# A change to a kernel

A Trainium2 kernel in raw Bass. Each change is traced through the code before it is run; then its result is given, and at the end why.

## The inputs

From the reference program:

~~~python
D_MODEL = 1024
BATCH = 1
SEQ = 256
DEPTH = 2
GRID_W = 64
CTX_LEN = 256
HEAD_DIM = 64
D_CONV = 512
CONV_K = 31
NA_HEADS = 8
NA_MAX_ROWS = 8
NA_COLS = 16
WA_HEADS = 8
WA_KV_HEADS = 2
WA_WINDOW = 128
WA_BLOCK = 128
ROPE_BASE = 10000.0
EPS = 1e-6
D_NA = NA_HEADS * HEAD_DIM
D_WA = WA_HEADS * HEAD_DIM
D_WA_KV = WA_KV_HEADS * HEAD_DIM
SPLIT_SIZES = (2 * D_CONV, D_CONV, D_NA, D_NA, D_NA, D_NA, D_WA, D_WA_KV, D_WA_KV, D_WA, 3 * D_MODEL)
D_IN = sum(SPLIT_SIZES)
SPLIT_POINTS = tuple(int(v) for v in np.cumsum(SPLIT_SIZES)[:-1])
SPLIT_STARTS = (0,) + SPLIT_POINTS
NSA_HEADS = 8
NSA_GROUPS = 2
CMP_BLOCK = 32
CMP_STRIDE = 16
CMP_HIDDEN = 256
SEL_BLOCK = 64
SEL_TOPK = 8
NSA_WINDOW = 512
SWA_HEADS = 8
SWA_GROUPS = 2
SWA_WINDOW = 128
FOX_HEADS = 8
FOX_GATE_BIAS = 3.0
Q_BLOCK = 128
REL_BUCKETS = 32
REL_MAX_DIST = 128
D_FF = 2816
N_BRANCH = 3
LN_EPS = 1e-5
DN_ALPHA = (2 * DEPTH) ** 0.25
DN_BETA = (8 * DEPTH) ** -0.25
W_A = NSA_HEADS * HEAD_DIM
def setup_inputs(seed=0):
    out = dict(first_inputs(seed))
    for name, value in second_inputs(seed + 1).items():
        if name != "x":
            out[name + "_2"] = value
    return out
def setup_inputs(seed=0):
    import zlib
    import numpy as np
    out = dict(_drawn_inputs(seed))
    spreads = {}
    factors = {'ctx': 3.548,
     'norm_g': 8.0,
     'b_ada': 5.718,
     'conv_b': 8.0,
     'cln_g': 8.0,
     'cln_b': 8.0,
     'na_q_norm': 8.0,
     'na_k_norm': 8.0,
     'na_rpb': 8.0,
     'wa_q_norm': 8.0,
     'wa_k_norm': 8.0,
     'wa_sink': 8.0,
     'cmp_pe_k_2': 8.0,
     'cmp_pe_v_2': 7.578,
     'cmp_k_w1_2': 3.358,
     'cmp_k_w2_2': 3.446,
     'swa_sinks_2': 8.0,
     'fox_b_f_2': 64.0,
     'b_gate_2': 64.0}
    for name, (base, spread) in spreads.items():
        noise = np.random.default_rng([zlib.crc32(name.encode()), seed]).standard_normal(out[name].shape)
        drawn = base * np.exp(spread * noise) if base else spread * noise
        out[name] = jnp.asarray(drawn.astype(out[name].dtype))
    for name, factor in factors.items():
        out[name] = (out[name] * factor).astype(out[name].dtype)
    return out
~~~

## The kernel

This version passes the check below. Parts that the changes do not touch are left out, as marked.

~~~python
from contextlib import ExitStack
import numpy as np
import concourse.bass as bass
from concourse import mybir
F32 = mybir.dt.float32
F32R = mybir.dt.float32r
ALU = mybir.AluOpType
ACT = mybir.ActivationFunctionType
AX = mybir.AxisListType
P = 128
D = 1024
KT = D // P
S = 256
# ... lines 14 to 22 left out
CB = 16
# ... lines 24 to 38 left out
ADA_CHUNKS = 12
ADA_FIRST = 8
# ... lines 41 to 54 left out
    at, out = 0, {}
# ... lines 56 to 67 left out
VECS, N_VEC = _columns([
# ... lines 69 to 76 left out
        self.sem, self.n = sem, 0
def build(nc, wstream, xT, ctxT, cT, consts, vecs, rpb, rel, out):
    ctx = ExitStack()
    with ctx:
        names = {}
        def sb(name, shape, dt=F32, stack=ctx, side="left"):
            names[name] = names.get(name, 0) + 1
            if names[name] > 1:
                name = f"{name}_{names[name]}"
            return stack.enter_context(nc.sbuf_tensor(name, shape, dt, side=side))
        def count(name):
            return Count(ctx.enter_context(nc.semaphore(name)))
        ring = sb("ring", [P, RING, CB * P])
        w_hi = sb("w_hi", [P, 2, CB * P], F32R)
# ... lines 91 to 98 stand in the diff
        vec = sb("vec", [P, DEPTH, N_VEC])
        psum = ctx.enter_context(nc.psum_tensor("psum", [P, 4096], F32))
        def const(name, rows=P):
            a, b = CONSTS[name]
            return cst[0:rows, a:b]
        def par(layer, name):
            a, b = VECS[name]
            return vec[:, layer, a:b]
        landed = [count("landed_even"), count("landed_odd")]
        hi_done = count("hi_done")
        split_done = count("split_done")
        chunk_done = count("chunk_done")
        acc_free = count("acc_free")
        loaded = count("loaded")
        step = count("step")
# ... lines 114 to 119 stand in the diff
        tile_done = count("tile_done")
        updated = count("updated")
        centred = count("centred")
        squared = count("squared")
        rooted = count("rooted")
        scaled_x = count("scaled_x")
        affine = count("affine")
        upper = count("upper")
        lower = count("lower")
# ... lines 129 to 144 left out
        g0 = [0]
# ... lines 146 to 152 left out
        def round_next(act, i, s):
            c = g0[0] + s + 1
            act.wait_ge(landed[c % 2].sem, 16 * (c // 2 + i + 1))
            if c > 1 or not isinstance(i, int) or i:
                act.wait_ge(chunk_done.sem, c - 1 + 2 * i)
            for half in range(2):
                round_half(act, c, i, half)
        def round_half(act, c, i, half):
            h = slice(half * HALF, (half + 1) * HALF)
            act.activation(w_hi[:, c % 2, h], ring[:, (c + 2 * i) % RING, h], ACT.Copy).then_inc(hi_done.sem, 1)
# ... lines 163 to 166 left out
        def rest_half(dve, c, i, half):
            h = slice(half * HALF, (half + 1) * HALF)
            dve.wait_ge(hi_done.sem, 2 * c + 1 + half + 4 * i)
            dve.tensor_tensor(w_lo[:, c % 2, h], ring[:, (c + 2 * i) % RING, h],
                              w_hi[:, c % 2, h].bitcast(F32), ALU.subtract).then_inc(split_done.sem, 1)
# ... lines 172 to 189 left out
        def acc(s, n, at=0):
            a = 2048 * ((g0[0] + s) % 2) + at
            return psum[:, a:a + n]
        def pe_half(pe, i, s, half):
            pe.wait_ge(split_done.sem, 2 * (g0[0] + s) + 1 + half + 4 * i)
        def pe_acc(pe, i, s):
            c = g0[0] + s
            if c > 1 or not isinstance(i, int) or i:
                pe.wait_ge(acc_free.sem, c - 1 + 2 * i)
        def three(pe, o, w_cols, c, hi, lo, first, last):
            pe.matmul(o, w_hi[:, c, w_cols], hi, start=first, stop=False)
            pe.matmul(o, w_hi[:, c, w_cols], lo, start=False, stop=False)
            return pe.matmul(o, w_lo[:, c, w_cols], hi, start=False, stop=last)
        def pe_columns(pe, i, s, hi, lo, tok, kt=KT, before=None, out=None, half_read=None):
            if out is None:
                pe_acc(pe, i, s)
                out = acc(s, CB // kt * tok)
            c = (g0[0] + s) % 2
            for m in range(CB // kt):
                for k in range(kt):
                    n = m * kt + k
                    if n % (CB // 2) == 0:
                        pe_half(pe, i, s, 2 * n // CB)
                    if before and m == 0:
                        before(k)
                    mm = three(pe, out[:, m * tok:m * tok + tok], slice(n * P, n * P + P), c, hi(k), lo(k), k == 0,
# ... lines 216 to 221 stand in the diff
            pe_half(pe, 0, 0, 1)
            for k in range(KT):
                before(k)
                for m in range(2):
                    mm = three(pe, acc(0, tok, m * 512), slice((m * KT + k) * P, (m * KT + k + 1) * P), g0[0] % 2,
                               hi(k), lo(k), k == 0, k == KT - 1)
            mm.then_inc(chunk_done.sem, 1)
        def pe_rows(pe, i, s, tok, cols):
            pe_acc(pe, i, s)
            c = (g0[0] + s) % 2
            for t in range(tok // P):
                for k in range(KT):
                    if t == 0 and k % (KT // 2) == 0:
                        pe_half(pe, i, s, 2 * k // KT)
                    o = acc(s, cols, t * 256)
                    w = slice(k * 256, k * 256 + cols)
                    hi, lo = x_hi[:, k, t * P:t * P + P], x_lo[:, k, t * P:t * P + P]
                    pe.matmul(o, hi, w_hi[:, c, w], start=k == 0, stop=False)
                    pe.matmul(o, lo, w_hi[:, c, w], start=False, stop=False)
                    mm = pe.matmul(o, hi, w_lo[:, c, w], start=False, stop=k == KT - 1)
            mm.then_inc(chunk_done.sem, 1)
        def pe_stacked(pe, i, s, o, both, first, last):
            c = (g0[0] + s) % 2
            for k in range(KT):
                if k % (KT // 2) == 0:
                    pe_half(pe, i, s, 2 * k // KT)
# ... lines 248 to 250 left out
            mm.then_inc(chunk_done.sem, 1)
# ... lines 252 to 255 left out
        def start_stage(c_in):
            with nc.Block() as block:
# ... lines 258 to 264 left out
                def _(act):
                    act.dma_start(c_in[:], cT).then_inc(loaded.sem, 16)
                    act.wait_ge(landed[0].sem, 16)
                    for half in range(2):
                        h = slice(half * HALF, (half + 1) * HALF)
                        act.activation(w_hi[:, 0, h], ring[:, 0, h], ACT.Copy).then_inc(hi_done.sem, 1)
                    act.wait_ge(loaded.sem, 16)
                    act.activation(c_in[:], c_in[:], ACT.Silu).then_inc(step.sem, 1)
# ... lines 273 to 290 left out
        def modulation(dve, o, b_ada, at, turned_to, m0):
# ... lines 292 to 296 left out
            dve.wait_ge(modulated.sem, m0 + 1)
            dve.tensor_tensor(o, v[:, :, 2:4], o, ALU.add).then_inc(modulated.sem, 1)
# ... lines 299 to 303 left out
        def mod_stage(mod, rows, tables):
            r0, lb, t0, m0 = rooted.n, loaded.n, rows_turned.n, modulated.n
            with nc.Block() as block:
                @block.sync
                def _(sp):
                    sp.wait_ge(read.sem, read.n + 2)
# ... lines 310 to 312 left out
                def _(pe):
                    turn_rows(pe, rows, 2 * KT, 0)
                    pe.matmul(psum[0:2 * HEADS, 2048:2048 + 511], tables[0][:], tables[1][:], start=True, stop=True
                              ).then_inc(read.sem, 1)
                @block.scalar
                def _(act):
                    inverse_root(act, psum[:, 1024:1024 + 2 * S], rs[:], eps_col, r0)
                    act.wait_ge(read.sem, read.n + 1)
                    act.activation(tables[2][:], psum[0:2 * HEADS, 2048:2048 + 511], ACT.Copy).then_inc(read.sem, 1)
# ... lines 322 to 334 left out
        def ada_stage(rows, scratch, tables):
# ... lines 336 to 339 left out
            with nc.Block() as block:
# ... lines 341 to 373 left out
                def _(act):
                    act.preload_act_table_set("natural_log")
                    for j in range(n):
                        i, s = j // 2, j % 2
                        round_next(act, i, s)
                        act.wait_ge(chunk_done.sem, g0[0] + s + 1 + 2 * i)
# ... lines 380 to 396 left out
        def inverse_root(act, mean_square, rs, eps, done):
            act.activation(rs, mean_square, ACT.Ln, bias=eps).then_inc(rooted.sem, 1)
            act.wait_ge(rooted.sem, done + 1)
# ... lines 400 to 403 left out
        def model_norm(mod, scales, scratch):
            m0, u0, l0, s0 = mixed.n, upper.n, lower.n, scaled_x.n
            def act_steps(act):
                for k in range(KT):
# ... lines 408 to 411 left out
                    o.then_inc(mixed.sem, 1)
                round_next(act, 0, 0)
            def pool_steps(pool):
                for k in range(KT):
                    pool.wait_ge(mixed.sem, m0 + k + 1)
                    pool.tensor_copy(x_hi[:, k, :], scratch(k)).then_inc(upper.sem, 1)
            def dve_steps(dve):
                for n in range(KT + 3):
# ... lines 420 to 422 left out
                    if k >= 0:
                        dve.wait_ge(upper.sem, u0 + k + 1)
                        dve.tensor_tensor(x_lo[:, k, :], scratch(k), x_hi[:, k, :].bitcast(F32), ALU.subtract
                                          ).then_inc(lower.sem, 1)
# ... lines 427 to 429 left out
            n = Norm(None, act_steps, dve_steps, lambda pe, k: pe.wait_ge(lower.sem, l0 + k + 1))
            n.pool = pool_steps
            return n
        class Moments:
# ... lines 434 to 452 left out
            def act(self, act, c):
                act.preload_act_table_set("natural_log")
                if self.more:
                    act.wait_ge(landed[c % 2].sem, 16 * (c // 2 + 1))
                    act.wait_ge(chunk_done.sem, c - 1)
# ... lines 458 to 471 left out
        def layer_norm(layer, which):
            gains, biases = par(layer, f"ln{which}_g"), par(layer, f"ln{which}_b")
            r0, s0, u0, l0 = rooted.n, scaled_x.n, upper.n, lower.n
# ... lines 475 to 477 left out
            def act_steps(act):
# ... lines 479 to 482 left out
                for k in range(KT):
                    act.wait_ge(lower.sem, l0 + k + 1)
                    act.activation(src(k), src(k), ACT.Identity, bias=biases[:, k:k + 1]).then_inc(affine.sem, 1)
            def dve_steps(dve):
                dve.wait_ge(rooted.sem, r0)
                for n in range(KT + 2):
# ... lines 489 to 492 left out
                    if 0 <= k < KT:
                        dve.wait_ge(upper.sem, u0 + k + 1)
                        dve.scalar_tensor_tensor(out=x_lo[:, k, 0:S], in0=src(k), scalar=biases[:, k:k + 1],
                                                 in1=x_hi[:, k, 0:S].bitcast(F32), op0=ALU.add, op1=ALU.subtract
                                                 ).then_inc(lower.sem, 1)
# ... lines 498 to 500 left out
            return Norm(None, act_steps, dve_steps, lambda pe, k: pe.wait_ge(lower.sem, l0 + k + 1))
# ... lines 502 to 514 left out
        class Attention:
# ... lines 516 to 589 left out
            def dve(self, dve, t):
# ... lines 591 to 625 left out
                if 0 <= v < self.U:
                    n, gate = self.steps[v]["n"], self.steps[v].get("gate")
# ... lines 628 to 634 left out
                if v in self.ends and self.halves:
                    pair = self.steps[v]["pair"]
                    hi, lo = self.dst(pair)
# ... lines 638 to 645 left out
            def act_turned(self, act, t):
                v = t - self.LAG_T
                if 0 <= v < self.U:
# ... lines 649 to 654 left out
                    act.activation(self.probT[0:w, v % self.TURNS, :, 0:n],
                                   psum[0:w, at:at + wide].rearrange("p (h k) -> p h k", h=2)[:, :, 0:n],
                                   ACT.Copy).then_inc(turned_sb.sem, 1)
            def act_exp(self, act, t):
# ... lines 659 to 672 left out
                if self.halves and v in self.ends:
                    pair = self.steps[v]["pair"]
                    hi, _lo = self.dst(pair)
                    act.wait_ge(summed.sem, self.at(summed, v))
                    act.activation(hi, self.out(pair)[:, 0:hi.shape[1]], ACT.Copy).then_inc(taken_hi.sem, 1)
        def attention_buffers(st, keys, turned_at=None, side="left"):
# ... lines 679 to 681 left out
        def merge_stage(layer, branches, y, sg, prod, op_hi, op_lo, tok, take_out, halves):
# ... lines 683 to 691 left out
            if later:
                first, gates = 2, ADA_CHUNKS - ADA_FIRST
# ... lines 694 to 705 left out
            u0, l0, m0, a0, w0 = upper.n, lower.n, mixed.n, added.n, gpart.n
# ... lines 707 to 754 left out
            with nc.Block() as block:
# ... lines 756 to 892 left out
                def _(dve):
# ... lines 894 to 898 left out
                    for j, (kind, b, i) in enumerate(seq):
# ... lines 900 to 918 left out
                        if kind == "gate":
# ... lines 920 to 923 left out
                            dve.tensor_tensor(branches[b][:, m, 0:tok], branches[b][:, m, 0:tok], prod[:, m, 0:tok],
                                              ALU.mult).then_inc(mixed.sem, 1)
                        if (kind, i) == ("merge", 0):
                            for h in range(2):
                                m = slice(2 * h, 2 * h + 2)
                                dve.wait_ge(upper.sem, u0 + per_branch * b + h + 1)
                                dve.tensor_tensor(op_lo[:, m, 0:tok], branches[b][:, m, 0:tok],
                                                  op_hi[:, m, 0:tok].bitcast(F32), ALU.subtract
                                                  ).then_inc(lower.sem, 1)
                        if kind == "proj":
# ... lines 934 to 936 left out
                            dve.wait_ge(chunk_done.sem, g0[0] + j + 1)
                            if b:
                                dve.wait_ge(mixed.sem, m0 + 2 * b + 2)
# ... lines 940 to 948 left out
                            for piece in range(2 if b else 0):
# ... lines 950 to 955 left out
                                dve.tensor_tensor(dest, dest, prod[:, m, 0:tok], ALU.add).then_inc(added.sem, 1)
# ... lines 957 to 1008 left out
        def block1(layer):
            tok = 2 * S if layer == 0 else S
            sets = tok // S
            with ExitStack() as st:
# ... lines 1013 to 1040 left out
                with ExitStack() as st2:
# ... lines 1042 to 1047 left out
                    def take_out(dve, j, i, out):
                        dve.wait_ge(chunk_done.sem, g0[0] + j + 1)
# ... lines 1050 to 1062 left out
        def glu_stage(layer, cpad, glu_gate, tok, norm, na_bias):
# ... lines 1064 to 1068 left out
            with nc.Block() as block:
# ... lines 1070 to 1080 left out
                def _(pe):
                    hi, lo = model_operand(tok)
# ... lines 1083 to 1099 left out
                def _(act):
                    norm.act(act)
                    for j in range(n):
                        if j:
                            round_next(act, j // 2, j % 2)
                        act.wait_ge(chunk_done.sem, g0[0] + j + 1)
# ... lines 1106 to 1122 left out
                def _(dve):
                    norm.dve(dve)
                    for j in range(n):
                        if j:
                            rest_next(dve, j // 2, j % 2)
                        if j >= 2:
                            m = slice(2 * j - 4, 2 * j - 2)
                            dve.wait_ge(acc_free.sem, g0[0] + j + 1)
                            for w in range(sets):
                                v = cpad[:, m, w, PAD:PAD + S]
                                dve.tensor_tensor(v, v, glu_gate[:, m, w * S:w * S + S], ALU.mult
                                                  ).then_inc(read.sem, 1)
# ... lines 1135 to 1174 left out
        def qkv_stage(layer, tok, conv, nq, nk, nv, wq, wk, wv, tmp, st):
# ... lines 1176 to 1195 left out
            with nc.Block() as block:
# ... lines 1197 to 1228 left out
                def _(act):
                    for j, (gain, t, o) in enumerate(plan):
                        round_next(act, j // 2, j % 2)
                        act.wait_ge(chunk_done.sem, g0[0] + j + 1)
                        if gain is None:
                            a = acc(j % 2, 1024).rearrange("p (t c) -> p t c", t=4)[:, :, 0:o.shape[2]]
                            act.activation(o, a, ACT.Copy).then_inc(acc_free.sem, 1)
                        else:
                            a = acc(j % 2, 2 * t).rearrange("p (m t) -> p m t", m=2)
                            act.wait_ge(read.sem, d0 + 4)
# ... lines 1239 to 1250 left out
                def _(dve):
                    first = VECS["na_q"][0]
                    for a in (0, 2):
                        dve.tensor_scalar(gains[:, a:a + 1], vec[:, layer, first + a:first + a + 1], DH ** -0.5,
                                          None, ALU.mult).then_inc(read.sem, 1)
                        dve.tensor_copy(gains[:, a + 1:a + 2], vec[:, layer, first + a + 1:first + a + 2]
                                        ).then_inc(read.sem, 1)
# ... lines 1258 to 1269 left out
                def _(pool):
                    def norm(e):
# ... lines 1272 to 1280 left out
                    def finish(e):
# ... lines 1282 to 1285 left out
                        pool.tensor_tensor(q, q, sines[:], ALU.add).then_inc(finished.sem, 1)
# ... lines 1287 to 1309 left out
        def steps_of(tok, q, k, group, vals, bias, sink, pair0):
            steps = []
            for pair in range(4):
                for tile in range(tok // P):
                    h = (2 * pair, 2 * pair + 1)
                    first = 0 if tile < 2 else S
# ... lines 1316 to 1324 left out
        def attend_both(layer, tok, conv, nq, nk, nv, na_bias, wq, wk, wv):
            with ExitStack() as st:
# ... lines 1327 to 1332 left out
                a = Attention(near + window, lambda pair: (nq, wq)[pair // 4][:, pair % 4, 0:tok],
                              attention_buffers(st, 2 * S))
                with nc.Block() as block:
# ... lines 1336 to 1340 left out
                    def _(dve):
                        cuts = [len(conv.order) - conv.LATER + round(conv.LATER * t / a.U) for t in range(a.U + 1)]
# ... lines 1343 to 1346 left out
                    @block.scalar
                    def _(act):
                        for t in range(a.length):
                            a.act_turned(act, t)
                            a.act_exp(act, t)
        for layer in range(DEPTH):
            block1(layer)
        rel_bias = sb("rel_bias", [P, 2 * HEADS, 256])
        cmp_bias = sb("cmp_bias", [P, HEADS, 2, NC_CMP])
        class RelBias:
            BANKS = (1, 2, 3, 5, 6, 7)
            def __init__(self):
                self.lb, self.f0, self.m0, self.b = loaded.n, parted.n, mixed.n, step.n
                loaded.n += 32
                parted.n += 2
                mixed.n += HEADS
                step.n += 1
            def bank(self, k):
                at = 512 * self.BANKS[k % 6]
                return psum[:, at:at + 512]
            def sync(self, sp):
                for h in (0, HEADS):
                    sp.dma_start(rel_bias[:, h:h + HEADS, :], bass.AP(
                        table.tensor, h * 511, [[1, P], [511, HEADS], [1, 256]])).then_inc(loaded.sem, 16)
            def pe(self, pe, part):
                pe.wait_ge(loaded.sem, self.lb + 32)
                for k in (range(6), range(6, 8))[part]:
                    if part:
                        pe.wait_ge(mixed.sem, self.m0 + k - 5)
                    mm = pe.matmul(self.bank(k), const("flip"), rel_bias[:, 2 * k:2 * k + 2, :], start=True, stop=True)
                mm.then_inc(parted.sem, 1)
            def dve(self, dve, part):
                dve.wait_ge(parted.sem, self.f0 + part + 1)
                for k in (range(6), range(6, 8))[part]:
                    dve.tensor_tensor(rel_bias[:, 2 * k:2 * k + 2, :], self.bank(k).rearrange("p (h k) -> p h k", h=2),
                                      const("causal" if k < 4 else "causal_band").unsqueeze(1).to_broadcast(
                                          [P, 2, 256]), ALU.add).then_inc(mixed.sem, 1)
                if part:
                    dve.wait_ge(mixed.sem, self.m0 + 4)
                    m = const("cmp_mask").rearrange("p (t c) -> p t c", t=2).unsqueeze(1).to_broadcast(
                        [P, HEADS, 2, NC_CMP])
                    dve.tensor_tensor(cmp_bias[:, :, 1, :], rel_bias[:, 0:HEADS, 31:256:16], m[:, :, 1, :], ALU.add)
                    dve.tensor_tensor(cmp_bias[:, :, 0, 0:7], rel_bias[:, 0:HEADS, 159:256:16], m[:, :, 0, 0:7],
                                      ALU.add)
                    dve.tensor_copy(cmp_bias[:, :, 0, 7:], m[:, :, 0, 7:]).then_inc(step.sem, 1)
        def ffn_stage(layer, norm, more=True, bias=None):
            lead = 2 if bias else 1
            at = S if bias else 0
            up, down = FFN_UP_CHUNKS, FFN_DOWN_CHUNKS
            order = [(m + (5 if (g0[0] + up - 1) % 2 else 1)) % KT for m in range(KT)]
            moments = Moments(order, 512 * order[0] + S, more)
            d0, v0 = tile_done.n, updated.n
# ... lines 1399 to 1408 stand in the diff
                def pairs_of(eng, chunk, between=None):
                    for i in range(lead):
                        chunk(i, 0)
                        chunk(i, 1)
                        if between:
                            between(eng, i)
                    with eng.Fori(lead, up // 2) as i:
                        chunk(i, 0)
                        chunk(i, 1)
                with nc.Block() as block:
                    @block.sync
                    def _(sp):
                        if bias:
                            bias.sync(sp)
# ... lines 1423 to 1434 stand in the diff
                            pe_half(pe, up // 2 + i, s, 1)
                            pe.wait_ge(lower.sem, l0 + 2 * s + 2 + 4 * i)
                            for m in order:
                                o = psum[:, 512 * m:512 * m + S]
                                for k in range(2):
                                    kt = 4 * i + 2 * s + k
                                    b = (k * KT + m) * P
                                    mm = three(pe, o, slice(b, b + P), c, h_hi[:, kt, :], h_lo[:, kt, :], False, k == 1)
                                mm.then_inc((chunk_done if m == order[-1] else tile_done).sem, 1)
                        def chunk(i, s, start):
                            c = (g0[0] + s) % 2
                            for k in range(2):
                                pe_half(pe, up // 2 + i, s, k)
                                kt = 4 * i + 2 * s + k
                                pe.wait_ge(lower.sem, l0 + 2 * s + k + 1 + 4 * i)
                                for m in order:
                                    if start and k == 0 and m == order[-2]:
                                        pe.wait_ge(acc_free.sem, g0[0] + up)
                                    b = (k * KT + m) * P
                                    o = psum[:, 512 * m:512 * m + S]
                                    pe.matmul(o, w_hi[:, c, b:b + P], h_hi[:, kt, :], start=start and k == 0,
                                              stop=False)
                                    pe.matmul(o, w_hi[:, c, b:b + P], h_lo[:, kt, :], start=False, stop=False)
                                    mm = pe.matmul(o, w_lo[:, c, b:b + P], h_hi[:, kt, :], start=False, stop=False)
                            mm.then_inc(chunk_done.sem, 1)
                        pe.wait_ge(acc_free.sem, g0[0] + up - 1)
# ... lines 1461 to 1467 left out
                    @block.scalar
                    def _(act):
                        if norm:
                            norm.act(act)
                        def chunk(i, s):
                            if not (norm and first(i, s)):
# ... lines 1474 to 1480 stand in the diff
                            round_next(act, i, 1)
                        round_next(act, (up + down) // 2, 0)
                        moments.act(act, g0[0] + up + down + 1)
                    @block.vector
                    def _(dve):
                        if norm:
                            norm.dve(dve)
# ... lines 1488 to 1497 stand in the diff
                        with dve.Fori(up // 2, (up + down) // 2) as i:
                            rest_next(dve, i, 0)
                            rest_next(dve, i, 1)
                        rest_next(dve, (up + down) // 2, 0)
                        dve.wait_ge(affine.sem, x0)
                        for n, m in enumerate(order):
                            if n < KT - 1:
                                dve.wait_ge(tile_done.sem, d0 + n + 1)
                            else:
                                dve.wait_ge(chunk_done.sem, g0[0] + up + down)
                            o = dve.scalar_tensor_tensor(out=x[:, m, 0:S], in0=x[:, m, 0:S], scalar=DN_ALPHA,
                                                         in1=psum[:, 512 * m:512 * m + S], op0=ALU.mult, op1=ALU.add)
# ... lines 1510 to 1513 left out
                        moments.dve(dve, g0[0] + up + down + 1)
                    @block.gpsimd
                    def _(pool):
                        def chunk(i, s):
                            j = 2 * i + s
                            pool.wait_ge(acc_free.sem, g0[0] + s + 1 + 2 * i)
                            pool.tensor_copy(h_hi[:, j, :], hid[:, s, :]).then_inc(upper.sem, 1)
                            pool.wait_ge(upper.sem, h0 + s + 1 + 2 * i)
                            pool.tensor_tensor(h_lo[:, j, :], hid[:, s, :], h_hi[:, j, :].bitcast(F32),
# ... lines 1523 to 1528 stand in the diff
            updated.n += KT - 1
            used(up + down)
        def mix_stage(layer):
            with ExitStack() as st:
                kv_cmp, prod = x[:, 0:4, S:], x[:, 0:4, S:]
                v_c = x[:, 4:8, S:]
                kkf = (x_hi[:, 0:4, S:], x_lo[:, 0:4, S:])
                qb = (x_hi[:, 4:8, S:], x_lo[:, 4:8, S:])
                qa = [sb("qa", [P, 4, S], F32R, stack=st) for _ in range(2)]
                v_b = sb("v_b", [P, 2, 160], stack=st, side="right")
# ... lines 1539 to 1573 left out
        def woven(steps, halves, extra=()):
            out, done = [], 0
# ... lines 1576 to 1582 left out
        def pe_half_columns(pe, j, half, hi, lo, kt, place, middle, before=None):
# ... lines 1584 to 1595 left out
        def pe_half_rows(pe, j, t, cols, middle):
# ... lines 1597 to 1601 left out
            for k in range(KT):
# ... lines 1603 to 1605 left out
                hi, lo = x_hi[:, k, t * P:t * P + P], x_lo[:, k, t * P:t * P + P]
# ... lines 1607 to 1641 left out
        def round_ahead(act, j, half):
            c = g0[0] + j + 1
            if half == 0:
                act.wait_ge(landed[c % 2].sem, 16 * (c // 2 + 1))
                act.wait_ge(chunk_done.sem, c - 1)
            round_half(act, c, 0, half)
        def attend_and_project(a, forget, plan):
# ... lines 1649 to 1654 left out
            with nc.Block() as block:
# ... lines 1656 to 1659 left out
                def _(pe):
                    hi, lo = model_operand(S)
                    split = SplitSteps(pe, a)
                    for what, j, half in items:
# ... lines 1664 to 1667 left out
                        else:
# ... lines 1669 to 1673 left out
                            if half:
                                mm.then_inc(chunk_done.sem, 1)
                @block.scalar
                def _(act):
                    def take(j):
                        kind, o, scale = plan[j]
                        act.wait_ge(chunk_done.sem, g0[0] + j + 1)
                        act.wait_ge(acc_free.sem, g0[0] + j)
                        if kind == "r":
                            act.activation(o, result(j)[:, :, 0:o.shape[2]], ACT.Copy).then_inc(acc_free.sem, 1)
                        else:
                            act.activation(o[0], result(j), ACT.Copy, scale=scale).then_inc(upper.sem, 1)
# ... lines 1686 to 1712 left out
        def attend_and_merge(a, branches, y, sg, prod, bias, moments):
# ... lines 1714 to 1720 left out
            u0, l0, a0, p0 = upper.n, lower.n, added.n, parted.n
# ... lines 1722 to 1731 left out
            with nc.Block() as block:
# ... lines 1733 to 1736 left out
                def _(pe):
                    hi, lo = model_operand(S)
                    split = SplitSteps(pe, a)
                    for what, j, half in items:
# ... lines 1741 to 1752 left out
                        elif kind == "out":
                            def y_made(k):
                                if k in (0, 4, 6) and i == 0:
                                    pe.wait_ge(lower.sem, l0 + (0, 4, 6).index(k) + 1)
# ... lines 1757 to 1760 left out
                        if half:
                            mm.then_inc(chunk_done.sem, 1)
# ... lines 1763 to 1766 left out
                def _(act):
                    def y_upper(m):
                        act.activation(x_hi[:, m, 0:S], y[:, m, :], ACT.Copy, scale=0.5).then_inc(upper.sem, 1)
                    def take(j):
                        kind, b, i = seq[j]
                        if kind == "merge":
                            act.wait_ge(chunk_done.sem, g0[0] + j + 1)
# ... lines 1774 to 1784 left out
                    def half_chunk(j, half):
# ... lines 1786 to 1788 left out
                        if (j, half) == (last_proj, 1):
                            act.wait_ge(chunk_done.sem, g0[0] + j)
# ... lines 1791 to 1795 left out
                def _(dve):
                    def y_lower(part, m):
                        dve.wait_ge(upper.sem, u0 + part + 1)
                        dve.scalar_tensor_tensor(out=x_lo[:, m, 0:S], in0=y[:, m, :], scalar=0.5,
                                                 in1=x_hi[:, m, 0:S].bitcast(F32), op0=ALU.mult, op1=ALU.subtract
                                                 ).then_inc(lower.sem, 1)
                    def take(j):
                        kind, b, i = seq[j]
                        if kind == "out":
                            xs = x[:, 2 * i:2 * i + 2, 0:S]
                            dve.wait_ge(chunk_done.sem, g0[0] + j + 1)
                            dve.scalar_tensor_tensor(out=xs, in0=xs, scalar=DN_ALPHA,
                                                     in1=acc(j, 2 * S).rearrange("p (m t) -> p m t", m=2),
                                                     op0=ALU.mult, op1=ALU.add).then_inc(acc_free.sem, 1)
# ... lines 1810 to 1812 left out
                        dve.wait_ge(chunk_done.sem, g0[0] + j + 1)
# ... lines 1814 to 1822 left out
                        for piece in range(2 if b else 0):
# ... lines 1824 to 1829 left out
                            dve.tensor_tensor(dest, dest, prod[:, m, :], ALU.add).then_inc(added.sem, 1)
# ... lines 1831 to 1845 left out
                    for m in range(2):
                        xs = x[:, KT - 2 + m, 0:S]
                        dve.wait_ge(*((tile_done.sem, tile_done.n + 1), (chunk_done.sem, g0[0] + n))[m])
                        dve.scalar_tensor_tensor(out=xs, in0=xs, scalar=DN_ALPHA, in1=acc(n - 1, S, 512 * m),
                                                 op0=ALU.mult, op1=ALU.add).then_inc((updated, acc_free)[m].sem, 1)
# ... lines 1851 to 1859 left out
        def project_and_compress(layer, plan, norm, kkc, vc, v_b, gates, st):
            flat = sb("flat", [P, 4, CMP_T // 2, NC_CMP], stack=st)
            sb("half_line", [P, HALF_LINE], stack=st)
            both = sb("both", [P, 2, CMP_T // 2, P], F32R, stack=st)
# ... lines 1864 to 1877 left out
            with nc.Block() as block:
                @block.sync
                def _(sp):
                    def double(t, done):
                        sp.dma_start(t[high, 0:4:2], t[low, 0:4:2]).then_inc(done.sem, 16)
                        sp.dma_start(t[low, 1:4:2], t[high, 1:4:2]).then_inc(done.sem, 16)
# ... lines 1884 to 1931 left out
                def _(act):
                    norm.act(act)
                    for j, (kind, o, scale) in enumerate(plan):
                        if j:
                            round_next(act, j // 2, j % 2)
                        act.wait_ge(chunk_done.sem, g0[0] + j + 1)
                        act.wait_ge(acc_free.sem, g0[0] + j)
                        a = result(j)
                        if kind == "r":
                            act.activation(o, a[:, :, 0:o.shape[2]], ACT.Copy).then_inc(acc_free.sem, 1)
                        elif kind == "kk":
                            act.activation(o[0], a, ACT.Copy, scale=scale).then_inc(upper.sem, 1)
                        else:
                            t = o if kind == "kv" else o[0]
                            act.activation(t[low, 0:4:2], a[low], ACT.Copy).then_inc(copied.sem, 1)
                            act.activation(t[high, 1:4:2], a[high], ACT.Copy
                                           ).then_inc((acc_free if kind == "kv" else upper).sem, 1)
                        if j == 4:
                            act.wait_ge(read.sem, rb + 16)
                            act.wait_ge(gpart.sem, gb + 1)
                            for w in range(2):
                                for g in range(2):
                                    act.activation(both[:, w, :, g * NC_CMP:(g + 1) * NC_CMP], flat[:, 2 * w + g, :, :],
                                                   ACT.Copy).then_inc(hpart.sem, 1)
                    for j in range(m):
# ... lines 1957 to 1960 left out
                        if j % 2:
                            act.wait_ge(chunk_done.sem, g0[0] + n + j + 1)
# ... lines 1963 to 2103 left out
        def nsa_steps(qs, kkc, kks, kkw, v_sw, vc, gates):
            steps = []
            for pair in range(4):
                g = pair // 2
                h = (2 * pair, 2 * pair + 1)
                for qt in range(2):
                    common = dict(q=[a[:, pair, qt * P:qt * P + P] for a in qs], at=qt * P, pair=pair)
                    def gate(n):
# ... lines 2112 to 2115 left out
                    for n, kk in enumerate((kks, kkw)):
                        steps.append(dict(common, k=[a[:, g, 0:P * (qt + 1)] for a in kk], n=P * (qt + 1),
# ... lines 2118 to 2120 left out
                                          first=False, last=n == 1, gate=gate(n + 1)))
# ... lines 2122 to 2210 left out
        at, main = n, 0
        for b, (gate, proj) in zip((1, 2, 0), ((N_GATE, "w_proj_b"), (W_GATE, "w_proj_c"), (A_GATE, "w_proj_a"))):
# ... lines 2213 to 2346 left out
~~~

## The check

Each version is built for the chip and then run in the instruction-level simulator with its race detector on. The run must end, and the outputs must be finite and agree with the reference within bounds. A version can fail by a data race, a semaphore race, a deadlock, NaN or inf, wrong values, a read of memory that it has not written, or a refusal by the build. The simulator fills memory that was never written with NaN and refuses most reads of bytes that still belong to an earlier tile.

## Change 1, to the kernel above

~~~diff
--- before.py
+++ after.py
@@ -91,8 +91,8 @@
         w_lo = sb("w_lo", [P, 2, CB * P], F32R)
         x = sb("x", [P, KT, 2 * S])
         sb("half_line", [P, HALF_LINE])
-        x_hi = sb("x_hi", [P, KT, 2 * S], F32R)
-        x_lo = sb("x_lo", [P, KT, 2 * S], F32R)
+        x_both = sb("x_both", [P, 2, KT, 2 * S], F32R)
+        x_hi, x_lo = x_both[:, 0], x_both[:, 1]
         sb("half_line", [P, HALF_LINE])
         sb("quarter_line", [P, HALF_LINE // 2], side="right")
         cst = sb("cst", [P, N_RESIDENT])
@@ -114,6 +114,9 @@
         read = count("read")
         mixed = count("mixed")
         gpart = count("gpart")
+        gate_summed = count("gate_summed")
+        up_summed = count("up_summed")
+        tails_taken = count("tails_taken")
         hpart = count("hpart")
         lpart = count("lpart")
         conv_step = count("conv_step")
@@ -216,6 +219,22 @@
                                k == kt - 1)
                     if half_read and n == CB // 2 - 1:
                         mm.then_inc(half_read.sem, 1)
+            mm.then_inc(chunk_done.sem, 1)
+        def pe_both_halves(pe, i, s, at, before=None):
+            c = (g0[0] + s) % 2
+            pe_acc(pe, i, s)
+            if before:
+                pe_half(pe, i, s, 1)
+            for n in range(CB):
+                k, m = divmod(n, 2) if before else (n % KT, n // KT)
+                if before:
+                    before(k)
+                elif k == 0:
+                    pe_half(pe, i, s, m)
+                w = slice((m * KT + k) * P, (m * KT + k + 1) * P)
+                o = acc(s, 2 * S, 2 * S * m)
+                pe.matmul(o, w_hi[:, c, w], x_both[:, :, k, at:at + S], start=k == 0, stop=False)
+                mm = pe.matmul(o[:, 0:S], w_lo[:, c, w], x_hi[:, k, at:at + S], start=False, stop=k == KT - 1)
             mm.then_inc(chunk_done.sem, 1)
         def pe_side_by_side(pe, hi, lo, before, tok=S):
             pe_acc(pe, 0, 0)
@@ -1399,10 +1418,12 @@
             def tile_ready(n):
                 return (updated.sem, v0 + n + 1) if n < KT - 1 else (acc_free.sem, g0[0] + up + down)
             r0, h0, l0, x0 = read.n, upper.n, lower.n, affine.n
+            gs0, us0, tt0 = gate_summed.n, up_summed.n, tails_taken.n
             with ExitStack() as st:
                 h_hi = sb("h_hi", [P, FT, S], F32R, stack=st)
                 h_lo = sb("h_lo", [P, FT, S], F32R, stack=st)
                 gate = sb("gate", [P, 2, S], stack=st)
+                tail = sb("tail", [P, 2, 2, S], stack=st)
                 hid = sb("hid", [P, 2, S], stack=st)
                 def first(i, s):
                     return isinstance(i, int) and (i, s) == (0, 0)
@@ -1423,12 +1444,8 @@
                         each_chunk(sp, min(up + down, CHUNKS + 1 - RING - g0[0]), lambda i, s: load_one(sp, i, s))
                     @block.tensor
                     def _(pe):
-                        hi, lo = (lambda k: x_hi[:, k, at:at + S]), (lambda k: x_lo[:, k, at:at + S])
                         def up_chunk(i, s):
-                            if norm and first(i, s):
-                                pe_side_by_side(pe, hi, lo, lambda k: norm.before(pe, k))
-                            else:
-                                pe_columns(pe, i, s, hi, lo, S)
+                            pe_both_halves(pe, i, s, at, norm and first(i, s) and (lambda k: norm.before(pe, k)))
                         pairs_of(pe, up_chunk, bias and bias.pe)
                         def last_chunk(i, s):
                             c = (g0[0] + s) % 2
@@ -1474,7 +1491,10 @@
                                 round_next(act, i, s)
                             act.wait_ge(chunk_done.sem, g0[0] + s + 1 + 2 * i)
                             act.wait_ge(acc_free.sem, g0[0] + s - 1 + 2 * i)
-                            act.activation(gate[:, s, :], acc(s, S), ACT.Silu).then_inc(read.sem, 1)
+                            act.activation(tail[:, s, :, :], acc(s, 4 * S).rearrange("p (m a t) -> p m a t", m=2, a=2)[:, :, 1, :],
+                                           ACT.Copy).then_inc(tails_taken.sem, 1)
+                            act.wait_ge(gate_summed.sem, gs0 + s + 1 + 2 * i)
+                            act.activation(gate[:, s, :], gate[:, s, :], ACT.Silu).then_inc(read.sem, 1)
                         pairs_of(act, chunk)
                         with act.Fori(up // 2, (up + down) // 2) as i:
                             round_next(act, i, 0)
@@ -1488,10 +1508,14 @@
                         def chunk(i, s):
                             if not (norm and first(i, s)):
                                 rest_next(dve, i, s)
+                            dve.wait_ge(lower.sem, l0 + s - 1 + 2 * i)
+                            dve.wait_ge(tails_taken.sem, tt0 + s + 1 + 2 * i)
+                            for m, (o, done) in enumerate(((gate, gate_summed), (hid, up_summed))):
+                                dve.tensor_tensor(o[:, s, :], acc(s, S, 2 * S * m), tail[:, s, m, :], ALU.add
+                                                  ).then_inc(done.sem, 1)
+                            dve.wait_ge(up_summed.sem, us0 + s + 1 + 2 * i)
                             dve.wait_ge(read.sem, r0 + s + 1 + 2 * i)
-                            dve.wait_ge(lower.sem, l0 + s - 1 + 2 * i)
-                            up_at = 512 if norm and first(i, s) else S
-                            dve.scalar_tensor_tensor(out=hid[:, s, :], in0=acc(s, S, up_at), scalar=0.5,
+                            dve.scalar_tensor_tensor(out=hid[:, s, :], in0=hid[:, s, :], scalar=0.5,
                                                      in1=gate[:, s, :], op0=ALU.mult, op1=ALU.mult
                                                      ).then_inc(acc_free.sem, 1)
                         pairs_of(dve, chunk, bias and bias.dve)
@@ -1523,6 +1547,9 @@
                                                ALU.subtract).then_inc(lower.sem, 1)
                         pairs_of(pool, chunk)
             read.n += up
+            gate_summed.n += up
+            up_summed.n += up
+            tails_taken.n += up
             upper.n += up
             lower.n += up
             tile_done.n += KT - 1
~~~

### Trace

1. The diff, hunk by hunk.
 - Setup: `x_hi` and `x_lo` become views of one `x_both` [P, 2, 8, 512] F32R.
 - Semaphores: new `gate_summed`, `up_summed` and `tails_taken`.
 - New `pe_both_halves`: it writes `acc(s, 2 * S, 2 * S * m)`, m = 0, 1.
 - `ffn_stage` setup: three base counts, and `tail` [P, 2, 2, 256] fp32.
 - PE: `up_chunk` calls the new function in place of `pe_side_by_side` and `pe_columns`.
 - ACT: copies the second half of each sum to `tail`, then applies Silu to `gate` in place.
 - DVE: adds the halves into `gate` and `hid`, then multiplies.
 - Tail: three counts rise by `up`.

2. Storage. Two F32R tensors of 8 * 512 * 4 = 16 KiB each become one of 32 KiB, so nothing grows there. `x_both[:, 0]` is [P, 8, 512], so every printed slice `x_hi[:, k, ...]` keeps its shape. `tail` adds 2 * 2 * 256 * 4 = 4 KiB while the stage lives. The RING and FT lines are left out, so no total can be formed.

3. The moving operand. `x_both[:, :, k, at:at + S]` is [P, 2, 256], or 512 columns, and `o` is `acc(s, 512, 512 * m)`, 512 fp32 in one bank. The Trainium skill's PSUM page limits a matmul output to one 2 KiB bank, and this fills it exactly. Partitions come from dim 0. The operand is legal.

4. Is the arithmetic right? Columns 0:256 of `o` receive w_hi*x_hi plus w_lo*x_hi; columns 256:512 receive w_hi*x_lo. Adding the halves gives the three terms of `three`. Only the matmul at k = 0 has `start`, and m = 0 and m = 1 lie in different banks, so one group's clear cannot touch the other. The last matmul with `stop` covers only 0:256; the PSUM page says `last_mm` has no observable effect on hardware, and that hardware allows a synchronised partial read. Weight index `(m * KT + k) * P` equals the old `n * P` with n = 8m + k. For an ordinary chunk `pe_half` is met at m = 0 and m = 1; with `before` half 1 is awaited first. The sums are right.

5. ACT and DVE handshake, j = 0. ACT waits for `chunk_done`, copies columns 256:512 of both banks, and increments `tails_taken` to tt0 + 1. DVE waits for that, adds to `gate` and `hid`, and increments `gate_summed` and `up_summed`. ACT waits for gs0 + 1, applies Silu, and increments `read`. DVE waits for us0 + 1 and r0 + 1, then multiplies and increments `acc_free`. No cycle appears: each wait names an earlier link.

6. Slot reuse, middle trip j = 6 (i = 3, s = 0). `tail[:, 0]` is rewritten after `acc_free` >= g0 + 5, which means chunk 4 is finished, its adds included. `hid[:, 0]` is rewritten after `lower` >= l0 + 5, when Pool has finished chunk 4. `gate[:, 0]` was last read by chunk 4's multiply, also covered by that chain. On the last trip, j = up - 1, the same formulas hold, and the counts advance by `up` afterwards. These buffers close.

7. Up banks across chunks. `pe_acc` for chunk j waits for `acc_free` >= g0 + j - 1, so chunk j - 2, of the same parity, has been drained. Within a chunk `tails_taken` separates ACT's PSUM reads from DVE's. Among up chunks alone the banks are safe.

8. Which banks do the chunks now occupy? `acc` gives `a = 2048 * ((g0[0] + s) % 2) + at`. Formerly `pe_columns` took `acc(s, CB // kt * tok)` = 16 / 8 * 256 = 512 columns at offset 0: banks 0 and 4 only. Now m = 1 takes offset 512, so banks 0, 1 and 4, 5 are used by every chunk. Only the old first chunk under a norm used the second bank. Does anything else in this stage use 1 or 5?

9. `RelBias` does: `BANKS = (1, 2, 3, 5, 6, 7)`, exactly those that the old layout left alone, and the diff leaves it as it was. It is woven in by `pairs_of(pe, up_chunk, bias and bias.pe)` with lead = 2. PE order with a bias is: chunk 0, chunk 1, `bias.pe` part 0, chunk 2, chunk 3, `bias.pe` part 1.

10. Run it with g0 even. Chunk 0 fills banks 0, 1 and chunk 1 fills banks 4, 5. Part 0 waits only for `loaded` >= lb + 32, then writes k = 0 into bank 1 and k = 3 into bank 5, 512 columns each with `start=True`. Does a line hold these until chunk 1's sums are read? ACT's read of bank 5 follows chunk 1's `chunk_done`, and DVE's add follows ACT's; PE waits for neither before part 0. The `loaded` wait counts the table DMAs and says nothing of them. So the k = 3 write and the reads of chunk 1's up sum in bank 5 are unordered. Chunk 0's bank 1 is equally unprotected: chunk 1's `pe_acc` requires only that the chunk before chunk 0 be drained. With g0 odd the two chunks exchange banks, and the same holds.

11. The other direction. Chunk 2 (g0 even) writes banks 0 and 1 after `acc_free` >= g0 + 1, set by DVE's chunk 0. `bias.dve` part 0, which reads bank 1 for k = 0, comes after DVE's chunk 1, so chunk 2 may overwrite the bias table before it is read. Chunk 3 does the same to bank 5, waiting only for chunk 1's release, which precedes `bias.dve`. Part 1's k = 6 returns to bank 1 after `mixed` >= m0 + 1, which orders it behind the bias read but not behind the reads of chunk 2.

12. Is a biased call made? The `ffn_stage` call lines are left out. `RelBias` reserves counts of `loaded`, `parted`, `mixed` and `step` in its constructor, and `rel_bias` is otherwise filled by no printed line, so its use through `bias` is the natural reading.

13. Weighing. Steps 10 and 11 give PE writes against ACT and DVE accesses in banks 1 and 5 with no semaphore between them. The PSUM page says that such same-bank accesses are not arbitrated. Wrong values would follow, but the unordered access comes first and holds on every schedule a race detector examines. The rest of the change closes. The forecast is a data race over PSUM banks in the feed-forward stage that carries the relative bias.

Verdict before the run: it fails with a data race (chance of passing: 5 in 100).

### Result

The version failed with a data race.

~~~text
PsumBankConflict: PSUM bank conflict (core 0): PE WRITE(psum) and the earlier Activation READ(psum) both use PSUM bank 1, partitions 0-31, and nothing orders them: the earlier instruction is Activation instruction #594 and engine PE is only synchronized with Activation instructions through #593.
Prior Instruction I-10879 : ACT Activation wait:S[acc_free]>=107 out=[dt.float32@tail_set:[[1024, 128], [1, 512]]] in=[dt.float32@psum_set+256:[[4096, 128], [512, 2], [1, 256]], 0, 1, 0] func=ActivationFunctionType.Copy  update:S[tails_taken]++1
Current Instruction I-10338 :  PE Matmult wait:S[loaded]>=192 out=[dt.float32@psum_set+512:[[4096, 128], [1, 512]]] in=[dt.float32@rel_bias_set:[[4096, 128], [1, 512]], dt.float32@cst_set+3038:[[3324, 128], [1, 128]]] start_tensor_calc=True stop_tensor_calc=True tile_size=(128, 128) tile_position=(0, 0) 
~~~

## Trying a fix

Steps 9 and 10 found this: the PE matmul, waiting `loaded` >= 192, writes `rel_bias` k = 0 at `psum` + 512, bank 1; ACT's `tail` copy, waiting `acc_free` >= 107, reads bank 1. `RelBias` needs banks 2, 3, 6, 7. The same slip: order[0], 5 or 1, lies in the last up chunk's banks, yet PE waits only for up - 1.

~~~diff
--- before.py
+++ after.py
@@ -1374,5 +1374,5 @@
         cmp_bias = sb("cmp_bias", [P, HEADS, 2, NC_CMP])
         class RelBias:
-            BANKS = (1, 2, 3, 5, 6, 7)
+            BANKS = (2, 3, 6, 7)
             def __init__(self):
                 self.lb, self.f0, self.m0, self.b = loaded.n, parted.n, mixed.n, step.n
@@ -1382,5 +1382,5 @@
                 step.n += 1
             def bank(self, k):
-                at = 512 * self.BANKS[k % 6]
+                at = 512 * self.BANKS[k % 4]
                 return psum[:, at:at + 512]
             def sync(self, sp):
@@ -1390,12 +1390,12 @@
             def pe(self, pe, part):
                 pe.wait_ge(loaded.sem, self.lb + 32)
-                for k in (range(6), range(6, 8))[part]:
+                for k in (range(4), range(4, 8))[part]:
                     if part:
-                        pe.wait_ge(mixed.sem, self.m0 + k - 5)
+                        pe.wait_ge(mixed.sem, self.m0 + k - 3)
                     mm = pe.matmul(self.bank(k), const("flip"), rel_bias[:, 2 * k:2 * k + 2, :], start=True, stop=True)
                 mm.then_inc(parted.sem, 1)
             def dve(self, dve, part):
                 dve.wait_ge(parted.sem, self.f0 + part + 1)
-                for k in (range(6), range(6, 8))[part]:
+                for k in (range(4), range(4, 8))[part]:
                     dve.tensor_tensor(rel_bias[:, 2 * k:2 * k + 2, :], self.bank(k).rearrange("p (h k) -> p h k", h=2),
                                       const("causal" if k < 4 else "causal_band").unsqueeze(1).to_broadcast(
@@ -1475,5 +1475,5 @@
                                     mm = pe.matmul(o, w_lo[:, c, b:b + P], h_hi[:, kt, :], start=False, stop=False)
                             mm.then_inc(chunk_done.sem, 1)
-                        pe.wait_ge(acc_free.sem, g0[0] + up - 1)
+                        pe.wait_ge(acc_free.sem, g0[0] + up)
                         chunk(0, 0, True)
                         chunk(0, 1, False)
~~~

The bias matmuls now share no bank with the up chunks. Four run in each part; k = 4 to 7 wait for `mixed` >= m0 + 1 to m0 + 4, the reads of the same banks. `parted` still rises by 2 and `mixed` by 8. The down product starts after every up sum is read, and that release needs no down work, so no cycle forms. The remaining risk lies in left-out lines, chiefly `Moments` and the norms. Chance of passing: 87 in 100.

The patched version passed the check.

The run confirms that the race is gone, and with it every fault that the check looks for; the patched version was not run on a chip. The bank lines are a cure. `g0[0] + up` holds all down tiles behind the last up release, though banks outside that chunk's pair are free. With `order` unchanged this place for the wait is needed, since the first down matmul already writes a bank of that pair; the free banks could start earlier only if `order` put them first. The count itself is a little later than the rule asks: `acc_free` rises with the multiply, after the adds that last read the up sums. The overlap of down tiles with the last up chunk's drain is given up, and the wait before `order[-2]` becomes redundant. This hunk was not tested alone.

## Why change 1 failed

The deciding rule comes from the message, and the PSUM page agrees: two engines on one bank and quadrant must be ordered. Before the change an ordinary up chunk stayed in bank 0 or 4, which kept the bias tables and the first down tile apart from it. The down phase falls under the same rule: a bank's first new write must follow the last read of the old sum. On a chip the overlap raises `PSUM_COLLISION` with bad data, and a late read would meet the overwritten sum; whether timing brings it about is not run.

The trace in hindsight. The forecast was right, by the real cause. Steps 8 to 10 decided it. Step 10 leads with bank 5, but its line that bank 1 is "equally unprotected" is the reported pair.

Step 13 is false in "The rest of the change closes". `order` begins at 5 or 1, the second bank of the last up chunk, and PE reached it after `g0[0] + up - 1` only; the wait for `g0[0] + up` came at `order[-2]`, bank 3 or 7. The patched version makes the later count the first wait. This second race was not shown by a run.

Step 12's guess at a biased call is settled by `rel_bias` in the message. Step 11 is false on chunk 3: besides chunk 1's release, PE waits in `pe_half` for weights that DVE splits in its chunk 2 (`rest_next`, taken to run one chunk ahead as `round_next` does). That comes after `bias.dve` part 0, so bank 5 has been read by then. Step 11's other overwrites were not shown by a run; the patched version's banks leave no room for them.

To carry over. When a matmul's output grows from one PSUM bank to two, list every other user of the second bank woven into the same stage, including the next phase's bank order, and find what orders each one's accesses against both the writes and the reads of the sum.
